# A change to a kernel

A Trainium2 kernel in Tile. Each change is traced through the code before it is run; then its result is given, and at the end why.

## The inputs

From the reference program:

~~~python
D_MODEL = 1024
BATCH = 1
SEQ = 256
DEPTH = 2
N_META = 16
N_MIXERS = 2
N_A_LAYERS = (DEPTH + 1) // 2
N_B_LAYERS = DEPTH // 2
DA_HEADS = 8
DA_HEAD_DIM = D_MODEL // (2 * DA_HEADS)
DA_V_DIM = 2 * DA_HEAD_DIM
Q_BLOCK = 128
SUBLN_EPS = 1e-5
RW_HEAD_DIM = 64
RW_HEADS = D_MODEL // RW_HEAD_DIM
RW_DECAY_LORA = 64
RW_AAA_LORA = 64
RW_GATE_LORA = 160
RW_N_MIX = 6
RW_LNX_EPS = 64e-5
D_FF = 2816
N_EXPERTS = 8
TOP_K = 2
D_FF_EXPERT = 3584
LN_EPS = 1e-5
DEEPNORM_ALPHA = (2.0 * DEPTH) ** 0.25
DEEPNORM_BETA = (8.0 * DEPTH) ** -0.25
kernel_name = 'hybrid_diffattn_rwkv7_moe_encoder'
~~~

The reference program's inputs, by name, type and shape:

~~~text
x: float32 [1, 256, 1024]
meta: float32 [16, 1024]
ln_g: float32 [2, 2, 1024]
ln_b: float32 [2, 2, 1024]
attn_w_in: float32 [1, 1024, 3072]
attn_w_o: float32 [1, 1024, 1024]
attn_lam_q1: float32 [1, 64]
attn_lam_k1: float32 [1, 64]
attn_lam_q2: float32 [1, 64]
attn_lam_k2: float32 [1, 64]
attn_subln_g: float32 [1, 128]
ffn_w_gate: float32 [1, 1024, 2816]
ffn_w_up: float32 [1, 1024, 2816]
ffn_w_down: float32 [1, 2816, 1024]
rw_mu: float32 [1, 2, 6, 1024]
rw_w_rkv: float32 [1, 3, 1024, 1024]
rw_w0: float32 [1, 2, 1024]
rw_w1: float32 [1, 2, 1024, 64]
rw_w2: float32 [1, 2, 64, 1024]
rw_a0: float32 [1, 2, 1024]
rw_a1: float32 [1, 2, 1024, 64]
rw_a2: float32 [1, 2, 64, 1024]
rw_g1: float32 [1, 1024, 160]
rw_g2: float32 [1, 160, 1024]
rw_k_k: float32 [1, 1024]
rw_k_a: float32 [1, 1024]
rw_r_k: float32 [1, 16, 64]
rw_lnx_g: float32 [1, 1024]
rw_lnx_b: float32 [1, 1024]
rw_w_o: float32 [1, 1024, 1024]
moe_w_router: float32 [1, 1024, 8]
moe_b_router: float32 [1, 8]
moe_w_gate: float32 [1, 8, 1024, 3584]
moe_w_up: float32 [1, 8, 1024, 3584]
moe_w_down: float32 [1, 8, 3584, 1024]
~~~

## The kernel

This version passes the check below. Parts that the changes do not touch are left out, as marked.

~~~python
import math
from contextlib import ExitStack
import concourse.bass as bass
import concourse.tile as tile
from concourse import mybir
F32 = mybir.dt.float32
F32R = mybir.dt.float32r
I32 = mybir.dt.int32
AF = mybir.ActivationFunctionType
OP = mybir.AluOpType
AX = mybir.AxisListType
PSUM = bass.MemoryType.PSUM
D = 1024
NF = 8
T = 272
# ... lines 16 to 18 left out
TQ = (0, 96, 176)
LAYOUT, WIDTH = {}, [0, 0, 0]
for _t, _n, _w in ((0, 'ident', 128), (0, 'ones_h', 128), (0, 'ones_d', 128), (0, 'toep', 448),
# ... lines 22 to 25 left out
def const_tables():
# ... lines 27 to 30 left out
    c['ident'] = p == r
    c['ones_d'] = np.full((128, 128), 1.0 / D)
    c['ones_h'] = np.full((128, 128), 1.0 / 128)
# ... lines 34 to 55 left out
class Trunk:
    def __init__(self, tc, I, out, dbg=None):
        self.tc, self.nc, self.I, self.out, self.dbg = tc, tc.nc, I, out, dbg or {}
        self.n_parts, self.n_loads, self.pool_every, self.wraw2 = 0, 0, 0, None
    def row_ap(self, src, offset, ap):
        return bass.AP(tensor=src.tensor, offset=src.offset + offset, ap=ap)
    def col(self, src, offset, n):
        return self.row_ap(src, offset, [[1, 128], [128, n]])
    def load(self, src, r0, kt, c0, nc_, pitch):
        self.n_loads += 1
        pool = self.wraw2 if self.wraw2 and self.n_loads % 9 > 2 else self.wraw
        raw = pool.tile([128, 2048], F32, name="w_raw")[:, :kt * nc_].rearrange("p (k c) -> p k c", k=kt)
        self.nc.sync.dma_start(raw, self.row_ap(src, r0 * pitch + c0, [[pitch, 128], [128 * pitch, kt], [1, nc_]]))
        return raw
    def parts(self, raw):
        nc = self.nc
        kt, n = raw.shape[1], raw.shape[2]
        f = lambda t: t[:, :kt * n].rearrange("p (k c) -> p k c", k=kt)
        hi = f(self.wsp.tile([128, 1024], F32R, name="w_hi"))
        lo = f(self.wsp.tile([128, 1024], F32R, name="w_lo"))
        nc.scalar.copy(hi, raw)
        self.n_parts += 1
        eng = nc.gpsimd if self.pool_every and self.n_parts % self.pool_every == 0 else nc.vector
        eng.tensor_tensor(lo, raw, hi.bitcast(F32), op=OP.subtract)
        return hi, lo
    def mm3(self, ps, wh, wl, xh, xl, start, stop):
        mm = self.nc.tensor.matmul
        mm(ps, wh, xh, start=start, stop=False)
        mm(ps, wh, xl, start=False, stop=False)
        mm(ps, wl, xh, start=False, stop=stop)
    def split(self, hi, lo, src):
        self.nc.scalar.copy(hi, src)
        self.nc.vector.tensor_tensor(lo, src, hi.bitcast(F32), op=OP.subtract)
# ... lines 89 to 92 left out
    def ln_add(self, f, ps, resid):
        nc = self.nc
        y = self.y[:, f, :]
        nc.vector.scalar_tensor_tensor(y, resid, ALPHA, ps, op0=OP.mult, op1=OP.add)
        if f == 0:
            nc.scalar.activation(self.ln_s[:, 1, :], y, AF.Square)
            nc.gpsimd.tensor_copy(self.ln_s[:, 0, :], y)
        else:
            sq = self.ln_sq.tile([128, T], F32, name="ln_q", bufs=2)
            nc.scalar.activation(sq, y, AF.Square)
            eng = nc.gpsimd if f < 6 else nc.vector
            eng.tensor_tensor(self.ln_s[:, 0, :], self.ln_s[:, 0, :], y, op=OP.add)
            eng.tensor_tensor(self.ln_s[:, 1, :], self.ln_s[:, 1, :], sq, op=OP.add)
    def ln_end(self, pool, psum, g, b, xo, hi, lo, tag):
        nc = self.nc
        ps = psum.tile([128, 2, 512], F32, name=tag, bufs=1)
# ... lines 109 to 112 left out
        nc.scalar.copy(st[:, 2, :], ps[:, 0, :T])
        nc.vector.tensor_tensor(st[:, 0, :], ps[:, 1, :T], st[:, 0, :], op=OP.subtract)
        nc.scalar.activation(st[:, 1, :], st[:, 0, :], AF.Ln, bias=self.eps_ln)
        nc.scalar.activation(st[:, 1, :], st[:, 1, :], AF.Exp, scale=-0.5)
        for f in range(NF):
            y, bf = self.y[:, f, :], b[:, f:f + 1]
            eng = nc.gpsimd if f % 2 else nc.vector
            eng.tensor_tensor(y, y, st[:, 2, :], op=OP.subtract)
        for f in range(NF):
            y, bf = self.y[:, f, :], b[:, f:f + 1]
            nc.vector.scalar_tensor_tensor(y, y, g[:, f:f + 1], st[:, 1, :], op0=OP.mult, op1=OP.mult)
            x = xo(f)
            if hi is None:
                nc.scalar.activation(x, y, AF.Identity, bias=bf)
            else:
                h, l = hi[:, f, :], lo[:, f, :]
                nc.scalar.activation(h, y, AF.Identity, bias=bf)
                nc.vector.scalar_tensor_tensor(l, y, bf, h.bitcast(F32), op0=OP.add, op1=OP.subtract)
                nc.gpsimd.tensor_tensor(x, h.bitcast(F32), l.bitcast(F32), op=OP.add)
    def constants(self, cp):
        nc, I = self.nc, self.I
        blobs = [cp.tile([128, w], F32, name=f"blob{t}") for t, w in enumerate(WIDTH[:2])]
        nc.scalar.dma_start(blobs[0], I['consts0'])
        self.late = [(blobs[1], I['consts1'])]
        self.c = {n: blobs[t][:, o:o + w] for n, (t, o, w) in LAYOUT.items() if t < 2}
        self.ident = self.c['ident']
        self.ones_d = self.c['ones_d']
        self.eps_ln = cp.tile([128, 1], F32, name="eps_ln")
        nc.vector.memset(self.eps_ln, LN_EPS)
        self.mhalf = cp.tile([128, 4], F32, name="mhalf")
        nc.vector.memset(self.mhalf, -0.5)
        self.alpha_i = cp.tile([128, 128], F32, name="alpha_i")
        self.pt = pt = cp.tile([128, 2, 128], F32, name="ptile")
        self.hkt = cp.tile([128, 2, 8], F32, name="hk")
        self.mu = pt[:, 0, 0:96].rearrange("p (n i f) -> p n i f", n=2, i=6)
        self.hw0 = pt[:, 0, 96:112]
        self.ha0 = pt[:, 0, 112:128]
        self.k_k, self.k_a, self.r_k = (pt[:, 1, 8 * i:8 * i + 8] for i in range(3))
        self.lng = pt[:, 1, 24:40].rearrange("p (j f) -> p j f", j=2)
        self.lnb = pt[:, 1, 40:56].rearrange("p (j f) -> p j f", j=2)
        self.lxg, self.lxb = pt[:, 1, 56:64], pt[:, 1, 64:72]
        self.g8 = pt[:, 1, 72:73]
        self.hk, self.ohk = self.hkt[:, 0, :], self.hkt[:, 1, :]
    def params(self, tmp, psum, tag):
        nc, I = self.nc, self.I
        rows = tmp.tile([128, 2, 128], F32, name="prow", bufs=1)
        nc.gpsimd.memset(rows[:, 1, :], 0.0)
        r = 0
        for t, n, k in ((1, 'attn_subln_g', 1), (0, 'rw_mu', 96), (0, 'rw_w0', 16), (0, 'rw_a0', 16), (1, 'rw_k_k', 8),
                        (1, 'rw_k_a', 8), (1, 'rw_r_k', 8), (1, 'ln_g', 16), (1, 'ln_b', 16), (1, 'rw_lnx_g', 8),
                        (1, 'rw_lnx_b', 8)):
            if t == 0 and n == 'rw_mu' or n == 'rw_k_k':
                r = 0
            at = 72 if n == 'attn_subln_g' else r
            nc.scalar.dma_start(rows[at:at + k, t, :], self.row_ap(I[n], 0, [[128, k], [1, 128]]))
            r += k
        ps = psum.tile([128, 2, 128], F32, name=tag, bufs=2)
        for t in range(2):
            nc.tensor.transpose(ps[:, t, :], rows[:, t, :], self.ident)
        pt = self.pt
        nc.vector.tensor_copy(pt, ps)
        nc.vector.tensor_scalar(pt[:, 0, 96:128], pt[:, 0, 96:128], 0.5, None, op0=OP.mult)
        nc.vector.tensor_scalar(self.g8, self.g8, 0.8, None, op0=OP.mult)
# ... lines 176 to 182 stand in the diff
        dist = ap_.tile([96, 3, T], F32R, name="dist", bufs=1)
        for t, q0 in enumerate(TQ):
            nc.vector.tensor_copy(dist[:, t, :], self.c['toep'][:96, 176 - q0:176 - q0 + T])
        eyes = ap_.tile([96, H, 96], F32R, name="eyes", bufs=1)
        for h in range(H):
            nc.scalar.activation(eyes[:, h, :], self.ident[:96, :96], AF.Copy, scale=-8.0 * 2.0 ** -(h + 1))
        ones_h = self.c['ones_h']
        eps = ap_.tile([128, 1], F32, name="eps_sub", bufs=1)
        nc.vector.memset(eps, 1e-5)
        g8 = self.g8
        lv = ap_.tile([128, 4, 64], F32, name="lv", bufs=1)
        for i, n in enumerate(('attn_lam_q1', 'attn_lam_k1', 'attn_lam_q2', 'attn_lam_k2')):
            nc.gpsimd.dma_start(lv[:, i, :], self.row_ap(I[n], 0, [[0, 128], [1, 64]]))
        ld = ap_.tile([128, 2], F32, name="ld", bufs=1)
        lp = ap_.tile([128, 2, 64], F32, name="lp", bufs=1)
        for i in range(2):
            nc.vector.scalar_tensor_tensor(lp[:, i, :], lv[:, 2 * i, :], 1.0, lv[:, 2 * i + 1, :],
                                           op0=OP.mult, op1=OP.mult, accum_out=ld[:, i:i + 1])
        nc.scalar.activation(ld, ld, AF.Exp)
# ... lines 202 to 290 stand in the diff
        with ExitStack() as stack:
            lp = stack.enter_context(tc.tile_pool(name="l0", bufs=1))
            xh = lp.tile([128, NF, T], F32R, name="xh")
            xl = lp.tile([128, NF, T], F32R, name="xl")
            oh = lp.tile([128, NF, T], F32R, name="oh")
            ol = lp.tile([128, NF, T], F32R, name="ol")
            self.ln_begin(lp)
            psum = stack.enter_context(tc.tile_pool(name="l0p", bufs=1, space=PSUM))
            acc_i = [0]
            def acc():
                acc_i[0] += 1
                tag, n = (("pj", 3), ("pt", 2), ("pj", 3), ("pt", 2), ("pj", 3))[acc_i[0] % 5]
                return psum.tile([128, 512], F32, name=tag, bufs=n)[:, :T]
            with tc.tile_pool(name="att", bufs=2) as ap_:
                xa = self.y.rearrange("p f t -> p (f t)")[:, :2 * D].rearrange("p (i d) -> p i d", i=2)
                xm = ap_.tile([16, D], F32, name="xm", bufs=1)
                nc.sync.dma_start(xa[:, 0, :], self.row_ap(I['x'], 0, [[D, 128], [1, D]]))
                nc.sync.dma_start(xm, self.row_ap(I['meta'], 0, [[D, 16], [1, D]]))
                nc.sync.dma_start(xa[:, 1, :], self.row_ap(I['x'], 128 * D, [[D, 128], [1, D]]))
                for f in range(NF):
                    ps = psum.tile([128, T], F32, name="pj", bufs=3)
                    fs = slice(f * 128, f * 128 + 128)
                    nc.tensor.transpose(ps[:, 0:16], xm[:, fs], self.ident[:16, :16])
                    for i in range(2):
# ... lines 315 to 335 stand in the diff
                    NH = 22
                    hh = fp.tile([128, NH, T], F32R, name="hh")
                    hl = fp.tile([128, NH, T], F32R, name="hl")
                    for c in range(11):
                        rg = self.load(I['ffn_w_gate'], 0, NF, c * 256, 256, 2816)
                        ru = self.load(I['ffn_w_up'], 0, NF, c * 256, 256, 2816)
                        ws = [(self.parts(rg[:, :, j * 128:j * 128 + 128]), self.parts(ru[:, :, j * 128:j * 128 + 128]))
                              for j in range(2)]
                        pss = [[acc() for _ in range(2)] for _ in range(2)]
                        for js in (((0, 1),) if c == 0 else ((0,), (1,))):
                            for k in range(NF):
                                for j in js:
                                    for i in range(2):
                                        w = ws[j][i]
                                        self.mm3(pss[j][i], w[0][:, k, :], w[1][:, k, :], xh[:, k, :], xl[:, k, :],
                                                 k == 0, k == NF - 1)
                        for j in range(2):
                            s = fp.tile([128, T], F32, name="ff_s", bufs=2)
                            nc.scalar.activation(s, pss[j][0], AF.Silu)
                            nc.vector.tensor_tensor(s, s, pss[j][1], op=OP.mult)
                            self.split(hh[:, 2 * c + j, :], hl[:, 2 * c + j, :], s)
                    nc.scalar.preload_act_table_set('natural_log_exp_and_others')
                    for f2 in range(4):
                        pss = [acc() for _ in range(2)]
                        for k0, kn in ((0, 8), (8, 8), (16, 6)):
                            raw = self.load(I['ffn_w_down'], k0 * 128, kn, f2 * 256, 256, D)
                            for j in range(2):
                                wh, wl = self.parts(raw[:, :, j * 128:j * 128 + 128])
                                for k in range(kn):
                                    kk = k0 + k
                                    self.mm3(pss[j], wh[:, k, :], wl[:, k, :], hh[:, kk, :], hl[:, kk, :],
                                             kk == 0, kk == NH - 1)
                        for j in range(2):
                            self.ln_add(2 * f2 + j, pss[j], xT[:, 2 * f2 + j, 1:T + 1])
                self.ln_end(lp, psum, self.lng[:, 1, :], self.lnb[:, 1, :], lambda f: xT[:, f, 1:T + 1], None, None, "ps_s")
                self.debug('h2', xT)
    def debug(self, name, xT):
        if name in self.dbg:
            for f in range(NF):
                self.nc.sync.dma_start(self.dbg[name][f], xT[:, f, 1:T + 1])
    def mixed(self, mp, i, split, to=None, t0=0):
        nc = self.nc
        res = []
        for f in range(NF):
            t = mp.tile([128, T], F32, name="mix_t", bufs=2)
            nc.vector.scalar_tensor_tensor(t, self.dxp[:, f, :], self.mu[:, 0, i, f:f + 1], self.xT[:, f, 1:T + 1],
                                           op0=OP.mult, op1=OP.add)
            if not split:
                o = to(f) if to else mp.tile([128, T], F32, name="mix_o", bufs=8)
                if f % 2:
                    nc.vector.scalar_tensor_tensor(o, self.dxn[:, f, t0:], self.mu[:, 1, i, f:f + 1], t[:, t0:],
                                                   op0=OP.mult, op1=OP.add)
                    res.append(o)
                    continue
                a = mp.tile([128, T], F32, name="mix_a", bufs=2)
                nc.scalar.activation(a, self.dxn[:, f, :], AF.Copy, scale=self.mu[:, 1, i, f:f + 1])
                nc.gpsimd.tensor_tensor(o, a[:, t0:], t[:, t0:], op=OP.add)
                res.append(o)
                continue
            nc.vector.scalar_tensor_tensor(t, self.dxn[:, f, :], self.mu[:, 1, i, f:f + 1], t, op0=OP.mult, op1=OP.add)
            h = mp.tile([128, T], F32R, name="mix_h", bufs=8)
            l = mp.tile([128, T], F32R, name="mix_l", bufs=8)
            self.split(h, l, t)
            res.append((h, l))
        return res
    def projections(self, lp, mp, psum):
        nc, I = self.nc, self.I
        xT = self.xT
        self.dxp = mp.tile([128, NF, T], F32, name="dxp")
        self.dxn = mp.tile([128, NF, T], F32, name="dxn")
        for f in range(NF):
            nc.vector.tensor_tensor(self.dxp[:, f, :], xT[:, f, 0:T], xT[:, f, 1:T + 1], op=OP.subtract)
            nc.gpsimd.tensor_tensor(self.dxn[:, f, :], xT[:, f, 2:T + 2], xT[:, f, 1:T + 1], op=OP.subtract)
        self.kT = lp.tile([128, NF, T], F32, name="kT")
        self.kk = lp.tile([128, NF, T], F32, name="kk")
        pss = psum.tile([16, T], F32, name="pss", bufs=1)
# ... lines 412 to 414 left out
        for c in range(4):
            raw = self.load(I['rw_w_rkv'], D, NF, c * 256, 256, D)
            for j in range(2):
                f = 2 * c + j
                wh, wl = self.parts(raw[:, :, j * 128:j * 128 + 128])
                ps = psum.tile([128, T], F32, name="pj")
                for k in range(NF):
                    self.mm3(ps, wh[:, k, :], wl[:, k, :], xs[k][0], xs[k][1], k == 0, k == NF - 1)
                nc.scalar.copy(self.kT[:, f, :], ps)
                q = mp.tile([128, T], F32, name="k_sq", bufs=2)
                nc.scalar.activation(q, ps, AF.Square, scale=self.k_k[:, f:f + 1])
                nc.tensor.matmul(pss, self.c['sel'][:, 16 * f:16 * f + 16], q, start=f == 0, stop=f == NF - 1)
# ... lines 427 to 430 left out
        for i, n, dst in ((3, 'rw_w1', self.tw), (4, 'rw_a1', self.ta)):
            xs = self.mixed(mp, i, False)
            w = self.wraw.tile([128, 2048], F32, name="w_raw")[:, :1024].rearrange("p (k d r) -> p k d r", k=NF, d=2)
            for d in range(2):
                nc.sync.dma_start(w[:, :, d, :], self.row_ap(I[n], d * D * 64, [[64, 128], [64 * 128, NF], [1, 64]]))
            ps = psum.tile([128, T], F32, name="pj")
            for k in range(NF):
                nc.tensor.matmul(ps, w[:, k].rearrange("p d r -> p (d r)"), xs[k], start=k == 0, stop=k == NF - 1)
            for d in range(2):
                s = slice(64 * d, 64 * d + 64)
                nc.scalar.activation(dst[s, d, :], ps[s], AF.Tanh if i == 3 else AF.Copy)
# ... lines 442 to 445 left out
        nc.scalar.activation(rn, pss, AF.Sqrt)
        nc.vector.tensor_scalar(rn, rn, 1e-12, None, op0=OP.max)
        nc.vector.reciprocal(rn, rn)
        for f in range(NF):
            ps = psum.tile([128, T], F32, name="pj")
# ... lines 451 to 454 left out
    def rv(self, sp, psum, f, S):
        nc = self.nc
        if f % 2 == 0:
            self.w_rv = [self.load(self.I['rw_w_rkv'], i * D, NF, f * 128, 256, D) for i in (0, 2)]
            self.w2a2 = sp.tile([128, 2, 256], F32, name="w2a2")
            for i, n in enumerate(('rw_w2', 'rw_a2')):
                nc.scalar.dma_start(self.w2a2[:, i, :], self.row_ap(self.I[n], f * 128, [[D, 128], [1, 256]]))
        S['w2'], S['a2'] = (self.w2a2[:, i, f % 2 * 128:f % 2 * 128 + 128] for i in range(2))
        S['r'] = sp.tile([128, T], F32, name="rT")
        S['v'] = sp.tile([128, T], F32, name="vT", bufs=3)
        for i, dst in enumerate((S['r'], S['v'])):
# ... lines 466 to 469 left out
            nc.scalar.copy(dst, ps)
    def gates(self, sp, psum):
        nc, I = self.nc, self.I
# ... lines 473 to 475 left out
        for h, (a, n) in enumerate(((0, 128), (128, 32))):
# ... lines 477 to 479 left out
            nc.scalar.activation(tg[:n, h, :], ps[:n, :256], AF.Tanh, scale=0.5)
            nc.vector.tensor_scalar(tg[:n, h, :], tg[:n, h, :], 0.5, 0.5, op0=OP.mult, op1=OP.add)
        g2 = self.wraw.tile([128, 2048], F32, name="w_raw").rearrange("p (h c) -> p h c", h=2)
        nc.sync.dma_start(g2[:, 0, :], self.row_ap(I['rw_g2'], 0, [[D, 128], [1, D]]))
        nc.sync.dma_start(g2[:32, 1, :], self.row_ap(I['rw_g2'], 128 * D, [[D, 32], [1, D]]))
        for f in range(NF):
            ps = psum.tile([128, T], F32, name="pf", bufs=1)
            fs = slice(f * 128, f * 128 + 128)
            nc.tensor.matmul(ps[:, :256], g2[:, 0, fs], tg[:, 0, :], start=True, stop=False)
            nc.tensor.matmul(ps[:, :256], g2[:32, 1, fs], tg[:32, 1, :], start=False, stop=True)
            nc.scalar.copy(self.gT[:, f, :], ps[:, :256])
    def scan_consts(self, sp):
# ... lines 492 to 497 left out
        self.X = [sp.tile([128, 4, 192], F32, name=f"X{i}", bufs=1) for i in range(6)]
# ... lines 499 to 504 left out
        for t in self.BK + self.X[0:2]:
            nc.vector.memset(t, 0.0)
    def bank(self, psum, tag="pi"):
        return psum.tile([128, 512], F32, name=tag, bufs=2)
    def prep(self, sp, psum, f, S):
        nc = self.nc
        LO, HI = slice(0, 64), slice(64, 128)
        kk, kT, rT, vT = self.kk[:, f, :], self.kT[:, f, :], S['r'], S['v']
# ... lines 513 to 518 left out
        S['X'], S['GA'], S['TK'], kds = [], [], [], []
        QC = S['QC'] = sp.tile([128, 8, 64], F32, name="QC")
        QD = S['QD'] = sp.tile([128, 9, 16], F32, name="QD")
        for d in range(2):
            ps = self.bank(psum, "pa")[:, :T]
            nc.tensor.matmul(ps, S['w2'], self.tw[:, d, :], start=True, stop=True)
            th = sp.tile([128, T], F32, name="th", bufs=1)
            nc.scalar.activation(th, ps, AF.Tanh, bias=self.hw0[:, 8 * d + f:8 * d + f + 1], scale=0.5)
            u = self.u[d]
            aux.tensor_scalar(m4(u, 1, 65), tok(th), 1.0, None, op0=OP.add)
            if d == 0:
                nc.gpsimd.tensor_scalar(u[:, 1:17], th[:, 0:16], 1.0, None, op0=OP.add)
            cs = sp.tile([128, 277], F32, name="cs", bufs=1)
            nc.vector.tensor_tensor_scan(cs, self.c['seg'], u, 0.0, op0=OP.mult, op1=OP.add)
            em = sp.tile([128, 277], F32, name="em", bufs=2)
            ep = sp.tile([128, 277], F32, name="ep", bufs=2)
            nc.scalar.activation(em, cs, AF.Exp, scale=-CD)
            nc.scalar.activation(ep, cs, AF.Exp, scale=CD)
# ... lines 537 to 542 left out
            ps = self.bank(psum, "pa")[:, :T]
            nc.tensor.matmul(ps, S['a2'], self.ta[:, d, :], start=True, stop=True)
            ta = sp.tile([128, T], F32, name="ta_")
            nc.scalar.activation(ta, ps, AF.Tanh, bias=self.ha0[:, 8 * d + f:8 * d + f + 1], scale=0.5)
            kd = sp.tile([128, T], F32, name="kd")
            nc.scalar.activation(kd, ta, AF.Identity, bias=self.ohk[:, f:f + 1], scale=self.hk[:, f:f + 1])
            aux.tensor_tensor(kd, kd, kT, op=OP.mult)
            kds.append(kd)
            nc.vector.scalar_tensor_tensor(ta, ta, 1.0, kk, op0=OP.add, op1=OP.mult)
            BK, X = self.BK[d], self.X[f % 3 * 2 + d]
# ... lines 553 to 557 left out
            aux.tensor_tensor(X[LO, :, 0:64], tok(kk)[LO], p_a[LO], op=OP.mult)
            nc.vector.tensor_tensor(X[:, :, 64:128], tok(rT), p_r, op=OP.mult)
            aux.tensor_tensor(X[HI, :, 128:192], tok(kk)[HI], p_a[HI], op=OP.mult)
# ... lines 561 to 566 left out
            if d == 1:
                pq = self.bank(psum, "pa").rearrange("p (c j) -> p c j", c=8)
                for c in range(4):
                    nc.tensor.matmul(pq[LO, c, :], X[:, c, 0:64], BK[:, c, 0, 0:64], start=True, stop=True)
                    nc.tensor.matmul(pq[HI, c, :], X[:, c, 128:192], BK[:, c, 1, 64:128], start=True, stop=True)
                gm = self.c['gmask'][:, 0:64].unsqueeze(1).to_broadcast([128, 4, 64])
                nc.vector.tensor_tensor(QC[:, 4:8, :], pq[:, 0:4, :], gm, op=OP.mult)
            strict, incl = (self.c['gmask'][:, 192 * d + o:192 * d + o + 64].unsqueeze(1).to_broadcast([128, 4, 64]) for o in (0, 64))
            for h, s, o in ((0, LO, HI), (1, HI, LO)):
                pg = self.bank(psum, "pa").rearrange("p (c a) -> p c a", c=4)
                for c in range(4):
                    nc.tensor.matmul(pg[:, c, :], BK[:, c, h, :], X[:, c, 64 * h:64 * h + 128], start=True, stop=True)
                al, rh = pg[:, :, 64 * h:64 * h + 64], pg[:, :, 64 - 64 * h:128 - 64 * h]
                if d == 0:
                    nc.vector.tensor_tensor(QC[s, 0:4, :], al[s], strict[s], op=OP.mult)
                nc.vector.tensor_tensor(X[o, :, 128 * h:128 * h + 64], al[o], strict[o], op=OP.mult)
                nc.vector.tensor_tensor(GA[:, :, h, :], rh, incl, op=OP.mult)
            for h, s in ((0, LO), (1, HI)):
                pt = self.bank(psum, "pa")[:, :256].rearrange("p (c j) -> p c j", c=4)
                for c in range(4):
                    nc.tensor.transpose(pt[:, c, :], BK[s, c, h, :], self.ident[s, s])
                nc.scalar.copy(TK[:, :, h, :], pt)
            S['X'].append(X)
            S['GA'].append(GA)
            S['TK'].append(TK)
# ... lines 592 to 594 left out
        for h, s in ((0, LO), (1, HI)):
            pg = self.bank(psum, "pa")
            nc.tensor.matmul(pg[:, 0:16], bkm[s, 64 * h:64 * h + 128], xm[s, h, 64 * h:64 * h + 16], start=True, stop=True)
            nc.tensor.transpose(pg[:, 64:128], bkm[s, 64 * h:64 * h + 128], self.ident[s, s])
            nc.vector.tensor_tensor(gsm[:, h, :], pg[:, 0:16], fm, op=OP.mult)
            nc.scalar.copy(tkm[:, h, :], pg[:, 64:128])
# ... lines 601 to 606 left out
        nc.gpsimd.tensor_tensor(b, kds[0][:, NMETA:], kds[1][:, NMETA:], op=OP.add)
        nc.vector.scalar_tensor_tensor(b, b, self.r_k[:, f:f + 1], rT[:, NMETA:], op0=OP.mult, op1=OP.mult)
        ps = self.bank(psum, "pa")
        nc.tensor.matmul(ps[:, :256], self.c['bones'], b, start=True, stop=True)
        S['bv'] = bv = sp.tile([128, 256], F32, name="bv", bufs=3)
        nc.vector.tensor_tensor(bv, ps[:, :256], vT[:, NMETA:], op=OP.mult)
    def values(self, sp, psum, f, S):
        nc = self.nc
        LO, HI = slice(0, 64), slice(64, 128)
        vT, rm = S['v'], self.rm[f % 2]
        R = S['R'] = sp.tile([128, 4, 2, 2, 64], F32, name="R")
        pv = self.bank(psum)[:, :320].rearrange("p (c j) -> p c j", c=5)
        for c in range(5):
            t0, n = (NMETA + 64 * c, 64) if c < 4 else (0, 16)
            nc.tensor.transpose(pv[0:n, c, :], vT[HI, t0:t0 + n], self.ident[HI, HI])
            nc.tensor.matmul(pv[64:64 + n, c, :], vT[LO, t0:t0 + n], self.ident[LO, LO], start=True, stop=True)
        for h, s in ((0, HI), (1, LO)):
            nc.scalar.copy(R[s, :, :, h, :], pv[s, 0:4, :].unsqueeze(2).to_broadcast([64, 4, 2, 64]))
            nc.vector.tensor_copy(rm[s.start:s.start + 16, h, :], pv[s.start:s.start + 16, 4, :])
        nc.gpsimd.memset(R[LO, 3, 1, 0, :], 0.0)
        nc.gpsimd.memset(R[HI, 3, 1, 1, :], 0.0)
    def inverse(self, sp, psum, S):
# ... lines 629 to 634 left out
        nc.vector.tensor_reduce(QD[:, 0:8, :], pr.rearrange("p q b i -> p q i b"), axis=AX.X, op=OP.add)
        H = ((0, slice(0, 64)), (1, slice(64, 128)))
        QL, RT, TF = self.QL, self.RT, S['TF']
        for h, s in H:
# ... lines 639 to 641 left out
        for i in range(15, 0, -1):
# ... lines 643 to 645 left out
            nc.vector.tensor_tensor(TD[:, :, i:16], TD[:, :, i:16], b, op=OP.add)
# ... lines 647 to 655 left out
        ps = self.bank(psum).rearrange("p (q j) -> p q j", q=8)
        for q in range(8):
            for h, s in H:
                nc.tensor.matmul(ps[s, q, :], QL[:, q, h, :], TT[:, q, :], start=True, stop=True)
        for h, s in H:
            nc.scalar.copy(RT[s, :, h, :], ps[s])
        ps = self.bank(psum).rearrange("p (q j) -> p q j", q=8)
        for q in range(8):
            for h, s in H:
                nc.tensor.matmul(ps[s, q, :], RT[:, q, h, :], T16[:, q, :], start=True, stop=True)
        nc.vector.tensor_tensor(T16, T16, ps, op=OP.add)
        TB = sp.tile([128, 512], F32, name="inv_s").rearrange("p (q j) -> p q j", q=8)
        nc.vector.transpose(flat(TB), flat(T16))
        for h, s in H:
            nc.scalar.copy(TF[s, 0:4, h, :], T16[s, 0:4, :])
            nc.scalar.copy(TF[s, 4:8, h, :], TB[s, 4:8, :])
        ps = self.bank(psum)[:, :256].rearrange("p (q j) -> p q j", q=8)
        A, B = slice(0, 32), slice(32, 64)
        for q in range(8):
            for h in range(2):
                a, b = slice(64 * h, 64 * h + 32), slice(64 * h + 32, 64 * h + 64)
                nc.tensor.matmul(ps[b, q, :], QC[a, q, B], TB[a, q, A], start=True, stop=True)
        R2 = sp.tile([128, 8, 32], F32, name="inv_r2", bufs=1)
        for h in range(2):
            b = slice(64 * h + 32, 64 * h + 64)
            nc.scalar.copy(R2[b], ps[b])
        ps = self.bank(psum)[:, :256].rearrange("p (q j) -> p q j", q=8)
        for q in range(8):
            for h in range(2):
                a, b = slice(64 * h, 64 * h + 32), slice(64 * h + 32, 64 * h + 64)
# ... lines 686 to 689 left out
        for h in range(2):
            a, b = slice(64 * h, 64 * h + 32), slice(64 * h + 32, 64 * h + 64)
            nc.vector.tensor_copy(TF[a, 0:4, h, B], ps[a, 0:4, :])
            nc.scalar.copy(TF[b, 4:8, h, A], ps[b, 4:8, :])
    def chain(self, sp, psum, f, S):
        nc = self.nc
        xm, rm, R, tkm = self.xm[f % 3], self.rm[f % 2], S['R'], S['tkm']
        LO, HI = slice(0, 64), slice(64, 128)
# ... lines 698 to 702 left out
        def state(d, c, pc, keep):
            for h, s in heads:
# ... lines 705 to 707 left out
                else:
                    nc.vector.scalar_tensor_tensor(R[s, c, d, h, :], pc[s, 2, :], e, Zk[d][s], op0=OP.mult, op1=OP.add)
# ... lines 710 to 713 left out
        nc.scalar.copy(wm, pc[:, 0, :])
        for s in (LO, HI):
            nc.tensor.matmul(pc[s, 1, :], S['Tm'][s, :], wm[s, :], start=True, stop=True)
        nc.scalar.copy(rm[LO, 0, :], pc[LO, 1, :])
# ... lines 718 to 721 left out
        py = psum.tile([128, 4, 2, 64], F32, name="py", bufs=1)
        for i in range(4):
            cs = (i, 3 - i)
            pcs = [steps(d) for d in range(2)]
            for d in range(2):
                for h, s in heads:
                    nc.tensor.matmul(pcs[d][s, 0, :], S['X'][d][:, cs[d], 128 * h:128 * h + 64], R[:, cs[d], d, h, :],
                                     start=True, stop=True)
            for d in range(2):
                for h, s in heads:
                    nc.tensor.matmul(py[s, cs[d], d, :], S['X'][d][s, cs[d], 64:128], R[s, cs[d], d, h, :], start=d == 0,
                                     stop=False)
            W = sp.tile([128, 2, 64], F32, name="W")
            for d in range(2):
                nc.scalar.copy(W[:, d, :], pcs[d][:, 0, :])
            for d in range(2):
                if i < 3 and (i or not d):
                    Zk[d] = sp.tile([128, 64], F32, name=f"Zk{d}")
                    for h, s in heads:
                        nc.scalar.activation(Zk[d][s], R[s, cs[d], d, h, :], AF.Copy, scale=pend[s, d, cs[d] - d:cs[d] - d + 1])
            for d in range(2):
                for h, s in heads:
                    nc.tensor.matmul(pcs[d][s, 1, :], S['TF'][:, 4 * d + cs[d], h, :], W[:, d, :], start=True, stop=True)
            for d in range(2):
                nc.scalar.copy(R[LO, cs[d], d, 0, :], pcs[d][LO, 1, :])
# ... lines 747 to 758 left out
    def outputs(self, sp, py):
        Y = sp.tile([128, 4, 64], F32, name="Y", bufs=1)
        self.nc.scalar.copy(Y, py[:, :, 0, :])
        self.nc.vector.tensor_tensor(Y, Y, py[:, :, 1, :], op=OP.add)
        return Y
    def norm(self, sp, psum, f, Y, bv):
        nc = self.nc
        LO, HI = slice(0, 64), slice(64, 128)
        st = sp.tile([128, 3, 4], F32, name="gn_s")
        nc.vector.tensor_reduce(st[:, 0, :], Y, axis=AX.X, op=OP.add)
        nc.vector.tensor_scalar(st[:, 0, :], st[:, 0, :], 1.0 / 64, None, op0=OP.mult)
        nc.gpsimd.tensor_tensor(Y, Y, st[:, 0, :].unsqueeze(2).to_broadcast([128, 4, 64]), op=OP.subtract)
        sq = sp.tile([128, 256], F32, name="tmp").rearrange("p (c j) -> p c j", c=4)
        nc.scalar.activation(sq, Y, AF.Square)
        nc.vector.tensor_reduce(st[:, 1, :], sq, axis=AX.X, op=OP.add)
        nc.vector.tensor_scalar(st[:, 1, :], st[:, 1, :], 1.0 / 64, 64e-5, op0=OP.mult, op1=OP.add)
        nc.gpsimd.tensor_tensor(st[:, 2, :], st[:, 1, :], self.mhalf, op=OP.pow)
        nc.vector.tensor_tensor(Y, Y, st[:, 2, :].unsqueeze(2).to_broadcast([128, 4, 64]), op=OP.mult)
        pt = self.bank(psum)
        for c in range(4):
            nc.tensor.transpose(pt[LO, 64 * c:64 * c + 64], Y[LO, c, :], self.ident[LO, LO])
            nc.tensor.matmul(pt[HI, 64 * c:64 * c + 64], Y[HI, c, :], self.ident[HI, HI], start=True, stop=True)
        o = sp.tile([128, 256], F32, name="tmp")
        nc.scalar.activation(o, pt[:, :256], AF.Identity, scale=self.lxg[:, f:f + 1], bias=self.lxb[:, f:f + 1])
        nc.gpsimd.tensor_tensor(o, o, bv, op=OP.add)
# ... lines 784 to 786 left out
    def rwkv(self, psums):
        tc, nc, I = self.tc, self.nc, self.I
        with tc.tile_pool(name="l1", bufs=1) as lp:
            with tc.tile_pool(name="wsp", bufs=4) as self.wsp, tc.tile_pool(name="mix", bufs=1) as mp, tc.tile_pool(name="mixp", bufs=4, space=PSUM) as psum:
                self.projections(lp, mp, psum)
            psum = psums.enter_context(tc.tile_pool(name="scanp", bufs=1, space=PSUM))
            with tc.tile_pool(name="scan", bufs=2) as sp:
                self.scan_consts(sp)
                S = [{} for _ in range(NF)]
                self.rv(sp, psum, 0, S[0])
                self.prep(sp, psum, 0, S[0])
                for t in [self.QL, self.RT, self.TF[0]] + self.X[2:]:
# ... lines 799 to 820 left out
    def out_begin(self, psum):
        nc = self.nc
        tags = (("pa", 2), ("pa", 2), ("pf", 1), ("pi", 2))
        acc = [psum.tile([128, 512], F32, name=n, bufs=b) for n, b in tags]
        self.acc = [acc[0:2], acc[2:4]]
# ... lines 826 to 870 left out
        nc, I = self.nc, self.I
# ... lines 872 to 895 left out
            pl = psum.tile([128, 8], F32, name="py", bufs=1)
# ... lines 897 to 903 left out
        nc.vector.tensor_reduce(m, lg, axis=AX.X, op=OP.max)
# ... lines 905 to 907 left out
        nc.vector.tensor_reduce(m, p, axis=AX.X, op=OP.add)
# ... lines 909 to 921 left out
        nc.vector.tensor_reduce(rank, cmp, axis=AX.X, op=OP.add)
# ... lines 923 to 926 left out
        nc.vector.tensor_reduce(m, p, axis=AX.X, op=OP.add)
        nc.vector.reciprocal(m, m)
        nc.vector.tensor_tensor(self.gate, p, m.unsqueeze(2).to_broadcast([128, 2, 8]), op=OP.mult)
        pp = psum.tile([128, 3, 8], F32, name="py", bufs=1)
        nc.tensor.matmul(pp[:, 0, :], self.c['before'], self.sel[:, 0, :], start=True, stop=True)
        nc.tensor.matmul(pp[:, 1, :], self.c['one'], self.sel[:, 0, :], start=True, stop=False)
        nc.tensor.matmul(pp[:, 1, :], self.c['before'], self.sel[:, 1, :], start=False, stop=True)
# ... lines 934 to 954 left out
        for i, src in enumerate((self.h3h, self.h3l)):
            x = mp.tile([128, NF, 128], F32R, name=f"xe{i}")
            for q in range(2):
                ps = psum.tile([128, 4, 128], F32, name="pt", bufs=2)
# ... lines 959 to 968 left out
        ps = psum.tile([128, 4, 128], F32, name="pt", bufs=2)
# ... lines 970 to 973 left out
    def halves(self, src, r0, kt, c0, n, pitch):
        raw = self.load(src, r0, kt, c0, n, pitch)
        step = 1024 // n
        return [self.parts(raw[:, i:i + step, :]) for i in range(0, kt, step)]
    def gate_up(self, mp, psum, xe, wsrc, between=None):
# ... lines 979 to 994 left out
    def hidden(self, mp, psum, s):
        nc = self.nc
        pt = psum.tile([128, 4, 128], F32, name="pt", bufs=2)
# ... lines 998 to 1019 left out
                ps = psum.tile([128, 512], F32, name="pt", bufs=2)
# ... lines 1021 to 1025 left out
    def finish(self, mp, psum, n, hid, src, pd, lists):
        e, j = divmod(n, 7)
        if j == 0:
            pd[e] = [psum.tile([128, 512], F32, name=f"pd{q}", bufs=2) for q in range(2)]
        self.down(hid, src(e, j), pd[e], j == 0, j == 6)
        if j == 6:
            self.combine(mp, psum, e, pd.pop(e), lists.pop(e)[1])
    def moe(self, ep, psums, scanp):
        tc, nc, I = self.tc, self.nc, self.I
# ... lines 1035 to 1037 left out
        with tc.tile_pool(name="wsp", bufs=5) as self.wsp, tc.tile_pool(name="wraw2", bufs=6) as self.wraw2, \
                tc.tile_pool(name="moe", bufs=2) as mp, ExitStack() as ps:
# ... lines 1040 to 1042 left out
            def src(e, j):
# ... lines 1044 to 1067 left out
            with tc.If(most > 128):
                for e in range(8):
                    xe, os = self.gather(mp, psum, e, 128)
                    acc = mp.tile([128, 2, 512], F32, name="acc", bufs=1)
                    nc.vector.memset(acc, 0.0)
                    with tc.For_i(0, 7, 1) as j:
                        pd = [psum.tile([128, 512], F32, name=f"pd{q}", bufs=2) for q in range(2)]
                        def dyn(kind, half):
                            raw = self.wraw.tile([128, 2048], F32, name="w_raw")
# ... lines 1077 to 1098 left out
    def build(self):
        tc, nc = self.tc, self.nc
        only = self.dbg.get('only')
        with tc.tile_pool(name="consts", bufs=1) as cp, tc.tile_pool(name="wraw", bufs=3) as self.wraw:
            self.constants(cp)
            if 'h2in' in self.I or 'tmoin' in self.I:
                with tc.tile_pool(name="cps", bufs=1, space=PSUM) as psum, tc.tile_pool(name="ctmp", bufs=1) as tmp:
# ... lines 1106 to 1110 left out
            xT = self.xT = self.act.tile([128, NF, T + 2], F32, name="xT")
# ... lines 1112 to 1116 left out
            elif 'tmoin' not in self.I:
                with tc.tile_pool(name="wsp", bufs=6) as self.wsp:
# ... lines 1119 to 1141 left out
def trunk(tc, I, out, dbg=None):
# ... lines 1143 to 1147 left out
def kernel(**inputs):
# ... lines 1149 to 1152 left out
    arrays, I = {}, {}
    given = {n: inputs[n] for n in _INS}
    given.update(const_tables())
    for n, a in given.items():
        a = np.ascontiguousarray(np.asarray(a))
        arrays[f"in_{n}_dram"] = a
        I[n] = nc.dram_tensor(f"in_{n}_dram", a.shape, mybir.dt.from_np(a.dtype), kind="ExternalInput").ap()
# ... lines 1160 to 1164 left out
~~~

## The check

Each version is built for the chip and then run in the instruction-level simulator with its race detector on. The run must end, and the outputs must be finite and agree with the reference within bounds. A version can fail by a data race, a semaphore race, a deadlock, NaN or inf, wrong values, a read of memory that it has not written, or a refusal by the build. The simulator fills memory that was never written with NaN and refuses most reads of bytes that still belong to an earlier tile. Tile gives a tile its slot at its first write; tiles of one tag take their slots in the order in which the code first writes them, while other ready work may be reordered; a deadlock over slots is found when the kernel is built.

## Change 1, to the kernel above

~~~diff
--- before.py
+++ after.py
@@ -176,7 +176,7 @@
         nc.vector.tensor_scalar(self.hkt[:, 0, :], self.k_a, 0.5, None, op0=OP.mult)
         nc.vector.tensor_scalar(self.alpha_i, self.ident, ALPHA, None, op0=OP.mult)
         nc.vector.tensor_scalar(self.hkt[:, 1, :], self.k_a, -0.5, 1.0, op0=OP.mult, op1=OP.add)
-    def attention(self, ap_, psum, xT, xh, xl, oh, ol):
+    def attention(self, ap_, psum, xT, xh, xl, oh, ol, fill):
         tc, nc, I = self.tc, self.nc, self.I
         w_in, H = I['attn_w_in'], 8
         nc.scalar.preload_act_table_set('natural_log_exp_and_others')
@@ -202,89 +202,117 @@
         nlam = ap_.tile([128, 1], F32, name="nlam", bufs=1)
         nc.vector.tensor_scalar(nlam, ld[:, 1:2], ld[:, 0:1], -0.2, op0=OP.subtract, op1=OP.add)
         raws, W = {}, {}
-        def weights(h):
+        def weights(h, i):
             if h % 2 == 0:
-                for i in range(3):
-                    raws[i] = self.load(w_in, 0, NF, i * D + h * 128, 256, 3 * D)
+                raws[i] = self.load(w_in, 0, NF, i * D + h * 128, 256, 3 * D)
             c0 = (h % 2) * 128
-            W[h] = [self.parts(raws[i][:, :, c0:c0 + 128]) for i in range(3)]
-        weights(0)
-        for h in range(H):
-            pq = []
-            for i in range(3):
-                ps = psum.tile([128, T], F32, name="pj", bufs=3)
-                wh, wl = W[h][i]
-                for k in range(NF):
-                    self.mm3(ps, wh[:, k, :], wl[:, k, :], xh[:, k, :], xl[:, k, :], k == 0, k == NF - 1)
-                pq.append(ps)
-            if h == 0:
-                self.params(ap_, psum, "pt")
-                for dst, src in self.late:
-                    nc.scalar.dma_start(dst, src)
-            if h + 1 < H:
-                weights(h + 1)
-            ps = pq[0]
-            A = ap_.tile([128, 2, T], F32R, name="att_q")
-            for c in range(2):
-                s, o = slice(64 * c, 64 * c + 64), slice(64 - 64 * c, 128 - 64 * c)
-                nc.scalar.copy(A[s, c, :], ps[s])
-                nc.vector.tensor_tensor(A[o, c, :], ps[s], A[s, c, :].bitcast(F32), op=OP.subtract)
-            ps = pq[1]
-            KH = ap_.tile([128, 2, T], F32R, name="att_kh")
-            KL = ap_.tile([128, T], F32R, name="att_kl")
-            for c in range(2):
-                s, o = slice(64 * c, 64 * c + 64), slice(64 - 64 * c, 128 - 64 * c)
-                nc.scalar.copy(KH[s, c, :], ps[s])
-                nc.scalar.copy(KH[o, c, :], ps[s])
-                nc.vector.tensor_tensor(KL[s, :], ps[s], KH[s, c, :].bitcast(F32), op=OP.subtract)
-            vT = ap_.tile([128, T], F32, name="att_v")
-            nc.scalar.copy(vT, pq[2])
+            W[h, i] = self.parts(raws[i][:, :, c0:c0 + 128])
+        H0 = {h: {} for h in range(H)}
+        def project(h, i):
+            ps = psum.tile([128, T], F32, name="pj", bufs=3)
+            wh, wl = W.pop((h, i))
+            for k in range(NF):
+                self.mm3(ps, wh[:, k, :], wl[:, k, :], xh[:, k, :], xl[:, k, :], k == 0, k == NF - 1)
+            s_, o_ = ((slice(64 * c, 64 * c + 64) for c in range(2)), (slice(64 - 64 * c, 128 - 64 * c) for c in range(2)))
+            if i == 0:
+                A = H0[h]['A'] = ap_.tile([128, 2, T], F32R, name="att_q")
+                for c, (s, o) in enumerate(zip(s_, o_)):
+                    nc.scalar.copy(A[s, c, :], ps[s])
+                    nc.vector.tensor_tensor(A[o, c, :], ps[s], A[s, c, :].bitcast(F32), op=OP.subtract)
+            elif i == 1:
+                KH = H0[h]['KH'] = ap_.tile([128, 2, T], F32R, name="att_kh")
+                KL = H0[h]['KL'] = ap_.tile([128, T], F32R, name="att_kl")
+                for c, (s, o) in enumerate(zip(s_, o_)):
+                    nc.scalar.copy(KH[s, c, :], ps[s])
+                    nc.scalar.copy(KH[o, c, :], ps[s])
+                    nc.vector.tensor_tensor(KL[s, :], ps[s], KH[s, c, :].bitcast(F32), op=OP.subtract)
+            else:
+                vT = H0[h]['vT'] = ap_.tile([128, T], F32, name="att_v")
+                nc.scalar.copy(vT, ps)
+        def values(h):
             pv = psum.tile([96, 3, 128], F32, name="pt", bufs=2)
             for t, k0 in enumerate(TQ):
-                nc.tensor.transpose(pv[:, t, :], vT[:, k0:k0 + 96], self.ident)
-            vh = ap_.tile([96, 3, 128], F32R, name="att_vh")
-            vl = ap_.tile([96, 3, 128], F32R, name="att_vl")
+                nc.tensor.transpose(pv[:, t, :], H0[h]['vT'][:, k0:k0 + 96], self.ident)
+            vh = H0[h]['vh'] = ap_.tile([96, 3, 128], F32R, name="att_vh")
+            vl = H0[h]['vl'] = ap_.tile([96, 3, 128], F32R, name="att_vl")
             self.split(vh, vl, pv)
             nc.gpsimd.memset(vh[0:16, 2, :].bitcast(F32), 0.0)
             nc.gpsimd.memset(vl[0:16, 2, :].bitcast(F32), 0.0)
-            aTh = ap_.tile([96, 3, T], F32R, name="att_ah")
-            aTl = ap_.tile([96, 3, T], F32R, name="att_al")
-            for t, q0 in enumerate(TQ):
-                sc = psum.tile([96, 2, 512], F32, name="ps_s", bufs=1)
-                for c in range(2):
-                    q = A[:, c, q0:q0 + 96]
-                    nc.tensor.matmul(sc[:, c, :T], q, KH[:, c, :], start=True, stop=False)
-                    nc.tensor.matmul(sc[:, c, :T], A[64 * c:64 * c + 64, c, q0:q0 + 96], KL[64 * c:64 * c + 64, :], start=False,
-                                     stop=False)
-                    nc.tensor.matmul(sc[:, c, :T], eyes[:, h, :], dist[:, t, :], start=False, stop=True)
-                m = ap_.tile([96, 6], F32, name="att_m", bufs=3)
-                nc.vector.tensor_reduce(m[:, 0:2], sc[:, :, :T], axis=AX.X, op=OP.max)
-                nc.vector.tensor_scalar(m[:, 0:2], m[:, 0:2], -0.125, None, op0=OP.mult)
-                p = ap_.tile([96, 2, T], F32, name="att_p", bufs=3)
-                for c in range(2):
-                    nc.scalar.activation(p[:, c, :], sc[:, c, :T], AF.Exp, bias=m[:, c:c + 1], scale=0.125,
-                                         accum_out=m[:, 2 + c:3 + c])
-                nc.vector.reciprocal(m[:, 4:6], m[:, 2:4])
-                nc.vector.tensor_scalar(p[:, 1, :], p[:, 1, :], m[:, 5:6], nlam[:96], op0=OP.mult, op1=OP.mult)
-                nc.vector.scalar_tensor_tensor(p[:, 0, :], p[:, 0, :], m[:, 4:5], p[:, 1, :],
-                                               op0=OP.mult, op1=OP.add)
-                pa = psum.tile([96, 3, 128], F32, name="pt", bufs=2)
-                for j, k0 in enumerate(TQ):
-                    nc.tensor.transpose(pa[:, j, :96], p[:, 0, k0:k0 + 96], self.ident[:96, :96])
-                self.split(aTh[:, :, q0:q0 + 96], aTl[:, :, q0:q0 + 96], pa[:, :, :96])
-            po = psum.tile([128, T], F32, name="po", bufs=1)
+            H0[h]['aT'] = [ap_.tile([96, 3, T], F32R, name="att_" + n) for n in ("ah", "al")]
+            H0[h]['p'] = {}
+        def scores(h, t):
+            q0 = TQ[t]
+            A, KH, KL = (H0[h][n] for n in ('A', 'KH', 'KL'))
+            sc = psum.tile([96, 2, 512], F32, name="ps_s", bufs=1)
+            for c in range(2):
+                nc.tensor.matmul(sc[:, c, :T], A[:, c, q0:q0 + 96], KH[:, c, :], start=True, stop=False)
+                nc.tensor.matmul(sc[:, c, :T], A[64 * c:64 * c + 64, c, q0:q0 + 96], KL[64 * c:64 * c + 64, :], start=False,
+                                 stop=False)
+                nc.tensor.matmul(sc[:, c, :T], eyes[:, h, :], dist[:, t, :], start=False, stop=True)
+            m = ap_.tile([96, 6], F32, name="att_m", bufs=3)
+            nc.vector.tensor_reduce(m[:, 0:2], sc[:, :, :T], axis=AX.X, op=OP.max)
+            nc.vector.tensor_scalar(m[:, 0:2], m[:, 0:2], -0.125, None, op0=OP.mult)
+            p = H0[h, t] = ap_.tile([96, 2, T], F32, name="att_p", bufs=3)
+            for c in range(2):
+                nc.scalar.activation(p[:, c, :], sc[:, c, :T], AF.Exp, bias=m[:, c:c + 1], scale=0.125,
+                                     accum_out=m[:, 2 + c:3 + c])
+            nc.vector.reciprocal(m[:, 4:6], m[:, 2:4])
+            nc.vector.tensor_scalar(p[:, 1, :], p[:, 1, :], m[:, 5:6], nlam[:96], op0=OP.mult, op1=OP.mult)
+            nc.vector.scalar_tensor_tensor(p[:, 0, :], p[:, 0, :], m[:, 4:5], p[:, 1, :], op0=OP.mult, op1=OP.add)
+        def turn(h, t):
+            q0 = TQ[t]
+            p = H0.pop((h, t))
+            pa = psum.tile([96, 3, 128], F32, name="pt", bufs=2)
+            for j, k0 in enumerate(TQ):
+                nc.tensor.transpose(pa[:, j, :96], p[:, 0, k0:k0 + 96], self.ident[:96, :96])
+            aTh, aTl = H0[h]['aT']
+            self.split(aTh[:, :, q0:q0 + 96], aTl[:, :, q0:q0 + 96], pa[:, :, :96])
+        def weigh(h):
+            po = H0[h]['po'] = psum.tile([128, T], F32, name="po", bufs=1)
+            (aTh, aTl), vh, vl = (H0[h][n] for n in ('aT', 'vh', 'vl'))
             for j in range(3):
                 self.mm3(po, vh[:, j, :], vl[:, j, :], aTh[:, j, :], aTl[:, j, :], j == 0, j == 2)
-            sq = ap_.tile([128, T], F32, name="att_sq")
+            sq = H0[h]['sq'] = ap_.tile([128, T], F32, name="att_sq")
             nc.scalar.activation(sq, po, AF.Square)
+        def finish(h):
             pm = psum.tile([128, T], F32, name="pt", bufs=2)
-            nc.tensor.matmul(pm, ones_h, sq, start=True, stop=True)
+            nc.tensor.matmul(pm, ones_h, H0[h]['sq'], start=True, stop=True)
             rs = ap_.tile([128, T], F32, name="att_rs")
             nc.scalar.activation(rs, pm, AF.Ln, bias=eps)
             nc.scalar.activation(rs, rs, AF.Exp, scale=-0.5)
             o = ap_.tile([128, T], F32, name="att_o")
-            nc.vector.scalar_tensor_tensor(o, po, g8, rs, op0=OP.mult, op1=OP.mult)
+            nc.vector.scalar_tensor_tensor(o, H0[h]['po'], g8, rs, op0=OP.mult, op1=OP.mult)
             self.split(oh[:, h, :], ol[:, h, :], o)
+            H0[h] = None
+        for i in range(3):
+            weights(0, i)
+        for i in range(3):
+            project(0, i)
+            weights(1, i)
+        self.params(ap_, psum, "pt")
+        for dst, src in self.late:
+            nc.scalar.dma_start(dst, src)
+        for h in range(H):
+            nxt = h + 1 < H
+            for i in range(3):
+                scores(h, i)
+                if i == 0:
+                    if h:
+                        weigh(h - 1)
+                    values(h)
+                else:
+                    turn(h, i - 1)
+                if nxt:
+                    project(h + 1, i)
+                    if h + 2 < H:
+                        weights(h + 2, i)
+                else:
+                    fill(i)
+                if i == 0 and h:
+                    finish(h - 1)
+            turn(h, 2)
+        weigh(H - 1)
+        finish(H - 1)
     def layer0(self):
         tc, nc, I = self.tc, self.nc, self.I
         xT = self.xT
@@ -315,21 +343,29 @@
                         nc.tensor.transpose(ps[:, 16 + 128 * i:144 + 128 * i], xa[:, i, fs], self.ident)
                     self.split(xh[:, f, :], xl[:, f, :], ps)
                     nc.gpsimd.tensor_tensor(xT[:, f, 1:T + 1], xh[:, f, :].bitcast(F32), xl[:, f, :].bitcast(F32), op=OP.add)
-                self.attention(ap_, psum, xT, xh, xl, oh, ol)
+                ws, pss = {}, {}
+                def out_weights(f):
+                    if f % 2 == 0:
+                        ws['raw'] = self.load(I['attn_w_o'], 0, NF, f * 128, 256, D)
+                    ws[f] = self.parts(ws['raw'][:, :, f % 2 * 128:f % 2 * 128 + 128])
+                def out_sum(f, ks):
+                    for k in ks:
+                        self.mm3(pss[f], ws[f][0][:, k, :], ws[f][1][:, k, :], oh[:, k, :], ol[:, k, :],
+                                 k == 0, k == NF - 1)
+                def fill(f):
+                    out_weights(f)
+                    pss[f] = psum.tile([128, T], F32, name="pj", bufs=3)
+                    out_sum(f, range(NF - 1))
+                self.attention(ap_, psum, xT, xh, xl, oh, ol, fill)
+                for f in range(3):
+                    out_sum(f, (NF - 1,))
+                    self.ln_add(f, pss[f], xT[:, f, 1:T + 1])
+                for f in range(3, NF):
+                    out_weights(f)
+                    pss[f] = acc()
+                    out_sum(f, range(NF))
+                    self.ln_add(f, pss[f], xT[:, f, 1:T + 1])
             if True:
-                for fg in ((0, 1, 2), (3, 4, 5), (6, 7)):
-                    ws = {}
-                    for f in fg:
-                        if f % 2 == 0:
-                            raw = self.load(I['attn_w_o'], 0, NF, f * 128, 256, D)
-                        ws[f] = self.parts(raw[:, :, f % 2 * 128:f % 2 * 128 + 128])
-                    pss = {f: acc() for f in fg}
-                    for k in range(NF):
-                        for f in fg:
-                            self.mm3(pss[f], ws[f][0][:, k, :], ws[f][1][:, k, :], oh[:, k, :], ol[:, k, :],
-                                     k == 0, k == NF - 1)
-                    for f in fg:
-                        self.ln_add(f, pss[f], xT[:, f, 1:T + 1])
                 self.ln_end(lp, psum, self.lng[:, 0, :], self.lnb[:, 0, :], lambda f: xT[:, f, 1:T + 1], xh, xl, "ps_s")
                 self.debug('h1', xT)
                 with tc.tile_pool(name="ffn", bufs=1) as fp:
~~~

### Trace

1. The hunks, in diff order.
 - `attention` takes a new argument `fill`.
 - `weights(h, i)` loads one `w_raw` part at a time and stores `W[h, i]`.
 - The head body is split into `project`, `values`, `scores`, `turn`, `weigh` and `finish`. State is in `H0`; tags are `pj` (3), `pt` (2), `ps_s` (1 buffer of two banks), `po` (1), and the `att_*` SBUF tags.
 - A new driver loop over `h` and `i` calls those pieces, with `project(h + 1, i)`, or `fill(i)` in the last head.
 - In `layer0`, `out_weights`, `out_sum` and `fill` are added. The output projection moves inside the `att` pool: f = 0..2 start in `fill`, f = 3..7 follow. The old grouped projection is removed.

2. Weight slots. `weights(0, 0..2)` loads three `w_raw` tiles and makes three pairs. Then `project(0, i)` precedes `weights(1, i)`, which reads the same raw tiles. At h = 0, i = 0, `weights(2, 0)` loads a fourth raw tile, into the slot whose last reader, `parts` for (1, 0), is already issued. Live `w_hi` tiles reach at most four during the loop, against `bufs=6`. In the last head `fill(0)` and `fill(1)` share one raw tile, `fill(2)` loads another, and three pairs stay live. `out_weights(3)` makes the fourth pair from the second raw tile. No slot waits on a later instruction.

3. PSUM slots. The tags occupy 3 + 2 + 2 + 1 = 8 banks, as the `ps_s` tile is 2 × 512 fp32, or 4 KiB. `project` evacuates its `pj` in the same call. Could `fill` exhaust `pj`? At h = 7 no `project` runs, so `pss[0..2]` take the three buffers and hold them open. Until `ln_add(0..2)`, nothing else asks for `pj`. Then `acc()` starts from count 1 and yields `pt`, `pj`, `pt`, `pj`, `pj` for f = 3..7, each drained by its own `ln_add`. That gives no cycle. Each open group has its own bank, so the bank-wide clearing of bits by a group's first matmul, as the Trainium skill's PSUM page states it, cannot touch another group.

4. SBUF rotation. At h = 0, `project(1, 0)` writes A(1) while A(0) is still needed by `scores(0, 1)` and `scores(0, 2)`; two buffers hold both. At h = 1, `project(2, 0)` needs the slot of A(0), last read by `scores(0, 2)`, already issued. `att_v` for h + 1 is written at i = 2, after `values(h)` read the previous one. `att_vh` for h follows `weigh(h - 1)`. `att_ah` gets its first write in `turn(h, 0)`, after the weighing of h - 1. `att_p` has at most two tiles live. `po` is written by `weigh(h - 1)` and last read by `finish(h - 1)`, before the next `weigh`. These close.

5. Names and dictionary keys. `H0[h, t]` is set in `scores` and popped in `turn`; for h = 7 the last `turn(7, 2)` precedes `weigh(7)`. `H0[h] = None` comes only at the end of `finish(h)`, with no later use of that entry. `s_` and `o_` are generators consumed once per call. `self.params` runs before the loop, so `g8` is written before the first `finish(0)` at h = 1. The operand engines are the old ones.

6. Who writes `oh` and `ol` before `fill` reads them? The reading line in `fill` is `out_sum(f, range(NF - 1))`. With NF = 8, k runs 0..6 and each `mm3` reads `oh[:, k, :]` and `ol[:, k, :]`. The only writer is `self.split(oh[:, h, :], ol[:, h, :], o)` in `finish(h)`.
 - First trip, h = 0: `finish` is not called, since `if i == 0 and h` is false.
 - Middle trip, h = 4, i = 0: `scores(4, 0)`, `weigh(3)`, `values(4)`, `project(5, 0)`, `weights(6, 0)`, `finish(3)`. Slice 3 is written at this point.
 - At h = 6, i = 0, `finish(5)` writes slice 5.
 - Last trip, h = 7, i = 0: `scores(7, 0)`, `weigh(6)`, `values(7)`, then `nxt` is false, so `fill(0)` runs. Only after it does `if i == 0 and h: finish(h - 1)` call `finish(6)`.
 So `fill(0)` issues matmuls with k = 6 on `oh[:, 6, :]` and `ol[:, 6, :]` while only slices 0..5 have been written.

7. Could scheduling put `finish(6)` ahead of that read? Tile derives dependencies from the order in which the code accesses tiles. The read is traced first, so the later `split` is a write after a read and must wait for it. The edge fixes the wrong order rather than curing it. Could earlier data make the bytes defined? `oh` and `ol` are fresh tiles of pool `l0`, and the only printed writes into them are those per-head `split` calls. Slice 6 has no writer before the read, on any schedule.

8. The rest of the moved reads. `fill(1)` and `fill(2)` come after `finish(6)` in the code, so their k = 0..6 slices are written. `out_sum(f, (7,))` for f = 0..2 comes after `finish(7)`. The f = 3..7 sums read all eight slices afterwards. `ln_add` overwrites `self.y`, whose view `xa` was last read by the opening transposes. `ln_begin` is left out, so where `ln_sq` lives cannot be shown, but `ln_add` used it before too.

9. Weighing. The slots, banks and rotations close. The decisive fault is in `fill(0)`: its k = 6 terms read `oh` and `ol` slice 6 one call before `finish(6)` writes them. It holds on every schedule and on the first run. The memory is unwritten and so NaN-filled; left to spread, that NaN would enter `pss[0]` and the layer norm. The read of unwritten bytes is met first, so the forecast is a failure by a read of memory never written, with NaN as the neighbouring form.

Verdict before the run: it reads memory that it has not written, or goes out of bounds (chance of passing: 4 in 100).

### Result

The version read memory that it had not written, or went out of bounds.

~~~text
RuntimeError: Attempt to read data for sbuf tensor oh_85 (id: 16) accessed memory that's uninitialized
~~~

## Trying a fix

Step 6 found it: tensor `oh_85` in the message is `oh`, whose slice k = 6 `fill(0)` reads ahead of `finish(6)`. A repair can defer that term; deferring it in `layer0` keeps the projection matmuls between `weigh(6)` and `finish(6)`, as the change intended.

~~~diff
--- before.py
+++ after.py
@@ -356,8 +356,8 @@
                     out_weights(f)
                     pss[f] = psum.tile([128, T], F32, name="pj", bufs=3)
-                    out_sum(f, range(NF - 1))
+                    out_sum(f, range(NF - 2))
                 self.attention(ap_, psum, xT, xh, xl, oh, ol, fill)
                 for f in range(3):
-                    out_sum(f, (NF - 1,))
+                    out_sum(f, (NF - 2, NF - 1))
                     self.ln_add(f, pss[f], xT[:, f, 1:T + 1])
                 for f in range(3, NF):
~~~

`fill` now reads slices 0..5, the last of them written by `finish(5)` at h = 6. Slices 6 and 7 are read after `attention` returns, when both are written. Each sum still covers k = 0..7 once, in order, with start at 0 and stop at 7. Tile counts and bank use do not change. What remains is a fault hidden behind the first, in the new rotation or the left-out `ln_begin`; the recounted slots show none, so a pass is likely. Chance of passing: 90 in 100.

The patched version passed the check.

The run confirms that deferring the k = 6 terms removes the refused read and that no second fault stops the check; the patched version was not run on a chip. The patch cures the fault. It defers more terms than the fault requires: `fill(1)` and `fill(2)` could have kept k = 6, since `finish(6)` precedes them. Calling `finish(6)` before `fill(0)` would be another place to mend, at the cost of the matmuls between `weigh(6)` and `finish(6)`.

## Why change 1 failed

The deciding rule is the check's refusal of a read of memory that was never written. Dependencies follow code order, so a later write waits behind an earlier read and never feeds it. Before the change the whole output projection stood after `self.attention` had returned, which protected these reads. By code order a chip would be harmed too: the matmul would take whatever SBUF held and put it into output tile 0. Not run there.

The trace in hindsight. The forecast was right. Step 6 decided it, by walking the last trip, and step 7 closed the escape through scheduling. Step 8 left the place of `ln_sq` open because `ln_begin` is left out. The failing run stops too early to test that, but the patched version keeps the same `ln_add` and passes. The slot, bank and rotation closures of steps 2 to 4 are likewise consistent with that pass.

To carry over. When work that reads per-iteration results is hoisted into the last trip of a pipelined loop, list which `finish` calls precede each hoisted call in code order, and check the range of the first one separately from the later ones.
